# A change to a kernel

A Trainium2 kernel in raw Bass. Each change is traced through the code before it is run; then its result is given, and at the end why.

## The inputs

From the reference program:

~~~python
D_MODEL = 2048
BATCH = 1
SEQ = 256
DEPTH = 2
CHUNK = 64
NORM_EPS = 1e-6
NEG_INF = -1e30
A_HEADS = 16
A_KV_HEADS = 4
A_GROUP = A_HEADS // A_KV_HEADS
A_HEAD_DIM = 64
A_WINDOW = 128
A_WIN_CHUNKS = A_WINDOW // CHUNK
A_BAND = A_WIN_CHUNKS * CHUNK
REL_BUCKETS = 32
REL_MAX_DIST = 128
B_HEADS = 8
B_KEY_DIM = 128
B_VAL_DIM = 128
B_CONV = 4
LRU_WIDTH = D_MODEL
LRU_BLOCKS = 8
LRU_BLOCK_W = LRU_WIDTH // LRU_BLOCKS
LRU_C = 8.0
LRU_CONV = 4
D_FF = 4 * D_MODEL
N_EVEN = (DEPTH + 1) // 2
N_ODD = DEPTH // 2
A_Q = A_HEADS * A_HEAD_DIM
A_KV = A_KV_HEADS * A_HEAD_DIM
B_QK = B_HEADS * B_KEY_DIM
B_V = B_HEADS * B_VAL_DIM
B_CONV_CH = 2 * B_QK + B_V
EVEN_SPLITS = (A_Q, A_KV, A_KV, B_CONV_CH, B_V, B_HEADS, B_HEADS)
EVEN_IN = sum(EVEN_SPLITS)
EVEN_MIX = A_Q + B_V
kernel_name = 'hybrid_swa_gdn_rglru_block'
~~~

The reference program's inputs, by name, type and shape:

~~~text
x: float32 [1, 256, 2048]
norm_g: float32 [2, 4, 2048]
w_in_even: float32 [1, 2048, 5648]
w_out_even: float32 [1, 2048, 2048]
attn_sinks: float32 [1, 16]
rel_bias: float32 [32, 16]
gdn_conv_w: float32 [1, 4, 3072]
gdn_a_log: float32 [1, 8]
gdn_dt_bias: float32 [1, 8]
gdn_norm_g: float32 [1, 128]
w_in_odd: float32 [1, 2048, 4096]
w_out_odd: float32 [1, 2048, 2048]
rec_conv_w: float32 [1, 4, 2048]
rec_conv_b: float32 [1, 2048]
lru_gate_w: float32 [1, 2, 8, 256, 256]
lru_gate_b: float32 [1, 2, 2048]
lru_lambda: float32 [1, 2048]
w_up: float32 [2, 2048, 8192]
w_down: float32 [2, 8192, 2048]
~~~

## The kernel

This version passes the check below. Parts that the changes do not touch are left out, as marked.

~~~python
from contextlib import ExitStack
import concourse.bass as bass
from concourse import mybir
import numpy as np
ALU = mybir.AluOpType
ACT = mybir.ActivationFunctionType
AXX = mybir.AxisListType.X
F32 = mybir.dt.float32
F32R = mybir.dt.float32r
P = 128
T = 256
D = 2048
KT = D // P
EPS = 1e-6
NEG = -1e30
HEADS_A, KV_HEADS, DH = 16, 4, 64
HEADS_B = 8
C = 128
# ... lines 19 to 21 left out
LRU_C = 8.0
PAIR = 2
BW = 512
SLOTS = 4
BT = BW // P
EVEN_ATT, EVEN_G = 3, 3
PP_IN = D // (P * PAIR)
# ... lines 29 to 51 left out
REL = 384
LEVELS = 7
K_ID, K_ONES, K_TRI = 0, P, 2 * P
K_LEV = 3 * P
NCONST = K_LEV + LEVELS * P
def t5_onehot():
    rel = np.arange(REL) - (T - 1)
    n = np.abs(rel)
    large = 8 + (np.log(np.maximum(n, 1).astype(np.float32) / np.float32(8)) / np.float32(np.log(16.0))
                 * np.float32(8)).astype(np.int32)
    b = np.where(rel > 0, 16, 0) + np.where(n < 8, n, np.minimum(large, 15))
    return (np.arange(32)[:, None] == b[None, :]).astype(np.float32)
def shape_constants():
    i = np.arange(P)
    c = np.zeros((P, NCONST), np.float32)
    c[:, K_ID:K_ID + P] = np.eye(P)
    c[:, K_ONES:K_ONES + P] = 1.0
    c[:, K_TRI:K_TRI + P] = i[:, None] <= i[None, :]
    for l in range(LEVELS):
        s = 1 << l
        j, q = i[:, None], i[None, :]
# ... lines 73 to 79 stand in the diff
        sems = {}
        def S(name):
            if name not in sems:
                sems[name] = ctx.enter_context(nc.semaphore(name))
            return sems[name]
        ps = ctx.enter_context(nc.psum_tensor("ps", [P, 8, 512], F32))
        raw = sb("raw", [P, SLOTS, PAIR * BW])
        wH = sb("wH", [P, SLOTS, PAIR, BW], F32R)
        wL = sb("wL", [P, SLOTS, PAIR, BW], F32R)
        x = sb("x", [P, KT, T])
        xs = sb("xs", [P, KT, 2, T], F32R)
        lowp = sb("lowp", [P, 2, BT, T])
        cols = sb("cols", [P, NCOLS])
        con = sb("con", [P, NCONST])
        r_pre = sb("r_pre", [P, T])
        r_post = sb("r_post", [P, T])
        ssq = sb("ssq", [P, BT, T])
        sq = sb("sq", [P, BT, T])
        ident, ones, tri = (con[:, k:k + P] for k in (K_ID, K_ONES, K_TRI))
        def g_col(layer, which, k):
# ... lines 100 to 120 left out
        bias = view(x_words, 0, (HEADS_A, T))
# ... lines 122 to 125 left out
        brow = at(20 * T, REL)[0:HEADS_A]
        oh_sb = at(22 * T, REL)[0:32]
        rel_sb = at(24 * T - HEADS_A, HEADS_A)[0:32]
# ... lines 129 to 143 left out
        with ExitStack() as tmp:
# ... lines 145 to 153 left out
            lc = sb("lc", [P, 8, KT], where=tmp)
# ... lines 155 to 158 left out
        EARLY = KT // 2 - 2
        FIRST_SPLITS = {1: (0,), 3: (1,), 5: (2, 3)}
        def first_split(phase, b):
            return EARLY if phase in ("up00", "up10") and isinstance(b, int) and b == 0 else 0
# ... lines 163 to 182 left out
            def link(self, ins):
                ins.then_inc(self.sem, 1)
                self.n = self.n + 1
                self.eng.wait_ge(self.sem, self.n)
# ... lines 187 to 192 left out
        def rep(ap, n):
            return ap.unsqueeze(len(ap.shape)).to_broadcast(list(ap.shape) + [n])
        def tokens(ap):
            return ap.unsqueeze(1).to_broadcast([P, BT, T])
        def tiles(buf, i, n=BT):
            return buf[:, n * i:n * i + n] if isinstance(i, int) else buf[:, bass.ds(n * i, n)]
        def one(buf, i):
            return buf[:, i] if isinstance(i, int) else buf[:, bass.ds(i, 1)].rearrange("p o t -> p (o t)")
        def col(i):
            return cols[:, i:i + 1] if isinstance(i, int) else cols[:, bass.ds(i, 1)]
# ... lines 203 to 227 left out
        STATS = {"even_pre": 0, "even_post": 1, "mlp0_pre": 2, "mlp0_post": 3,
                 "odd_pre": 4, "odd_post": 5, "mlp1_pre": 6, "mlp1_post": 7}
        PRES = {"even": 0, "mlp0": 1, "odd": 2, "mlp1": 3}
        LAYER = {"even": 0, "mlp0": 0, "odd": 1, "mlp1": 1}
        WHICH = {"even": 0, "mlp0": 2, "odd": 0, "mlp1": 2}
        lam = cols[:, COL_LAM:COL_LAM + KT]
        @block.sync
        def _(sp):
            sp.dma_start(cols[:, :], cols_d).then_inc(S("cols_in"), 16)
            for i in range(SLOTS):
                sp.dma_start(x[:, 4 * i:4 * i + 4], x_d[:, 4 * i:4 * i + 4]).then_inc(S(f"x_in{i}"), 16)
                for j in ((0, 1), (2, 3), (), ())[i]:
                    sp.dma_start(raw[:, j], stream_d[j]).then_inc(S(f"raw_in{j}"), 16)
            with sp.Fori(1, TOTAL_PAIRS // SLOTS) as q:
                for i in range(SLOTS):
                    sp.wait_ge(S("lo_ready"), SLOTS * (q - 1) + i + 1)
                    sp.dma_start(raw[:, i], stream_d[bass.ds(SLOTS * q + i, 1)].rearrange("o p n -> (o p) n")
                                 ).then_inc(S(f"raw_in{i}"), 16)
            for i in range(4):
                sp.wait_ge(S("x_ready"), 3 * KT + 4 * i + 4)
                sp.dma_start(out_d[:, 4 * i:4 * i + 4], x[:, 4 * i:4 * i + 4]).then_inc(S("out_stored"), 16)
# ... lines 249 to 257 stand in the diff
                m = STATS[name]
                for i in (1, 2):
                    pool.wait_ge(S("squared"), 4 * m + i + 1)
                    if i > 1:
                        pool.wait_ge(S("squares_added"), 2 * m + 1)
                    nc.gpsimd.tensor_tensor(ssq[:, :, :], ssq[:, :, :], sq[:, :, :], ALU.add
# ... lines 264 to 275 stand in the diff
                pool.dma_start(ksw[DH * j:DH * j + DH, :, :], att[DH * (1 - j):DH * (1 - j) + DH, 8:10, :]
                               ).then_inc(S("ksw_in"), 16)
            for g in range(2):
                for l in range(LEVELS):
                    if l == 0:
                        pool.wait_ge(S("at_ready"), g + 1)
                    else:
                        pool.wait_ge(S("p_ready"), LEVELS * g + l)
                    if l == 1:
                        pool.wait_ge(S("xt0_ready"), g + 1)
                    mask = con[:, K_LEV + l * P:K_LEV + (l + 1) * P].unsqueeze(1).to_broadcast([P, 2 * HG, C])
                    nc.gpsimd.tensor_tensor(flat(MT), flat(At), mask, ALU.mult).then_inc(S("mt_ready"), 1)
            pool.wait_ge(S("o_ready"), 2)
            pool.dma_start(x[:, :, :], x_d).then_inc(S("x_back"), 16)
            for name in list(STATS)[1:]:
                add_squares(name)
        @block.scalar
        def _(act):
            chain = Chain(act, S("act_chain"))
            ACTIVATE = nc.scalar.activation
# ... lines 296 to 301 left out
            def splits(q, i, a, b):
                for k in range(a, b):
                    split(q, i + SLOTS + k)
            def copy_low(q, done, B, s):
                act.wait_ge(S("slots_free"), SLOTS * q + done + SLOTS)
                ACTIVATE(lowp[:, s], ps[:, 4 * s:4 * s + 4, T:2 * T], ACT.Copy).then_inc(S("low_copied"), 1)
            def square(name, i, src):
                m = STATS[name]
                if i == 0 and m > 0:
                    act.wait_ge(S("sum_ready"), m)
# ... lines 312 to 314 left out
            def std(name, out, s):
                m = STATS[name]
                act.wait_ge(S("sum_ready"), m + 1)
                if name.endswith("_post") is False and m > 0:
                    pass
                ACTIVATE(out[:, :], ps[:, 4 * s + 3, 0:T], ACT.Sqrt, scale=1.0 / D, bias=eps_col
                         ).then_inc(S("std_ready"), 1)
            def operand(name, q):
                n = PRES[name]
                for k in range(KT):
                    if name == "even":
                        act.wait_ge(S(f"x_in{k // 4}"), 16)
                        act.wait_ge(S("cols_in"), 16)
                    else:
                        act.wait_ge(S("x_ready"), KT * (n - 1) + k + 1)
                    ACTIVATE(xs[:, k, 0, :], x[:, k, :], ACT.Copy, scale=g_col(LAYER[name], WHICH[name], k)
                             ).then_inc(S("xH_ready"), 1)
                    for j in FIRST_SPLITS.get(k, ()) if name == "even" else ():
                        split(0, j)
                    if k % 2 == 1 and k > 4:
                        splits(q, 0, k // 2 - 2, k // 2 - 1)
# ... lines 336 to 347 stand in the diff
                    ACTIVATE(r_col, ps[:, 7, T:T + NCH], ACT.Sqrt, scale=1.0 / D, bias=eps_col
# ... lines 349 to 354 stand in the diff
                    act.wait_ge(S("max_ready"), kv + 1)
                for hh in (2 * part, 2 * part + 1):
                    for c in range(NCH):
                        a, n = (0, C) if c == 0 else (C, 2 * C)
                        u = 4 * c + hh
                        ACTIVATE(sc_[:, hh, a:a + n], sc_[:, hh, a:a + n], ACT.Exp, bias=sm_[:, 1, u:u + 1],
                                 accum_out=sm_[:, 2, u:u + 1]).then_inc(S("exp_done"), 1)
                if part == 1:
                    ACTIVATE(sm_[:, 3, :], sm_[:, 4, :], ACT.Exp).then_inc(S("exp_done"), 1)
            def probs_out(kv):
                act.wait_ge(S("pt_mm"), kv + 1)
                ACTIVATE(pT, ps[:, 0:4, 0:3 * C], ACT.Copy).then_inc(S("pt_ready"), 1)
            def att_high(kv):
                act.wait_ge(S("att_o"), kv + 1)
                ACTIVATE(ms[:, 2 * kv:2 * kv + 2, 0, :], ps[:, 0:2, 0:T], ACT.Copy).then_inc(S("aH_ready"), 1)
            def silu(g, part, convs):
                act.wait_ge(S("conv_done"), convs)
                buf = qkvs[g][:, 0:8] if part == 0 else qkvs[g][:, 8:12]
                ACTIVATE(buf, buf, ACT.Silu).then_inc(S("silu_done"), 1)
            def qk_squares(g):
# ... lines 375 to 421 left out
            for p in range(EVEN_G * PP_IN):
                splits(0, starts["even_q0"][0] + p, 0, 1)
# ... lines 424 to 469 left out
            for idx in range(Q1_PAIRS + 4 * OA_PAIRS):
                splits(0, starts["even_q1"][0] + idx, 0, 1)
# ... lines 472 to 484 left out
            def to_y(name, b, q, pairs, s, last):
                splits(q, 0, 0, pairs if not last else pairs - SLOTS)
                copy_low(q, pairs, 0, s)
            def out_phase(phase, name, pairs, q0, s0, squares=True, ends=False, extra={}):
                for b in range(4):
                    q = q0 + b * pairs // SLOTS
                    own = pairs - SLOTS if ends and b == 3 else pairs
                    final = squares and b == 3 and not ends
                    for p in range(own - final):
                        splits(q, 0, p, p + 1)
                        if b == 0 and p in extra:
                            extra[p]()
                    copy_low(q, pairs, 0, (s0 + b) % 2)
                    if squares:
                        if phase in SECOND:
                            act.wait_ge(S("y_ready"), 4 * SECOND[phase] + b + 1)
                        else:
                            act.wait_ge(S("sets_free"), starts[phase][1] + b + 3)
                        square(name + "_post", b, y[:, 4 * b:4 * b + 4])
                if squares:
                    std(name + "_post", r_post, s0)
                    if not ends:
                        splits(q, 0, pairs - 1, pairs)
            def up_phase(phase, name):
# ... lines 509 to 518 stand in the diff
                block_(0, s0)
                block_(1, 1 - s0)
                def two_(i):
                    for u in range(2):
                        block_(2 * i + 2 + u, (s0 + u) % 2)
                fori(act, chain, UP_BLOCKS // 2 - 1, 0, two_)
            def phase_args(phase):
                return starts[phase][0] // SLOTS, starts[phase][1] % 2
            for b in range(4):
                p = starts["even_ob"][0] + OB_PAIRS * b
                splits(0, p, 0, OB_PAIRS if b < 3 else OB_PAIRS - 1)
                act.wait_ge(S("yE_ready"), b + 1)
                square("even_post", b, yE[:, 4 * b:4 * b + 4])
            std("even_post", r_post, 0)
            splits(0, p, OB_PAIRS - 1, OB_PAIRS)
            def mlp(l, name, ends):
                operand(name, starts[f"up{l}0"][0] // SLOTS)
                up_phase(f"up{l}0", name)
                out_phase(f"down{l}0", name, PP_DOWN, *phase_args(f"down{l}0"), squares=False)
                up_phase(f"up{l}1", name)
                out_phase(f"down{l}1", name, PP_DOWN, *phase_args(f"down{l}1"), ends=ends)
            mlp(0, "mlp0", False)
            operand("odd", starts["odd_x"][0] // SLOTS)
            p0, B0 = starts["odd_x"]
            def xb_high(b):
                act.wait_ge(S("xb_ready"), b + 1)
                ACTIVATE(xbs[:, 4 * b:4 * b + 4, 0, :], xb[:, 4 * b:4 * b + 4], ACT.Copy).then_inc(S("xbH"), 1)
# ... lines 546 to 551 stand in the diff
                    if b == 1 and p == 1:
# ... lines 553 to 560 stand in the diff
                act.wait_ge(S("slots_free"), p0 + 10 * it + u + 1 + SLOTS)
                for j in range(4):
                    sig = ACTIVATE(gt[:, u, j], ps[:, 4 * s + j, 0:T], ACT.Sigmoid,
                                   bias=col(COL_GB + KT * (j // 2) + 4 * it + 2 * u + j % 2))
                sig.then_inc(S("gates_out"), 1)
            def decays(it):
                act.wait_ge(S("gates_out"), 2 * it + 3)
                for u in range(2):
                    for j in range(2):
                        c_ = lc[:, 2, 4 * it + 2 * u + j:4 * it + 2 * u + j + 1]
                        ACTIVATE(th[:, u, j], gt[:, u, j], ACT.Tanh, scale=c_)
                        ACTIVATE(av[:, u, j], gt[:, u, j], ACT.Exp, scale=c_).then_inc(S("a_ready"), 1)
                act.wait_ge(S("a_ready"), 4 * it + 4)
                ACTIVATE(qv[:, :, :, :], av[:, :, :, :], ACT.Square).then_inc(S("a_squared"), 1)
            def root(it):
                act.wait_ge(S("q_ready"), it + 1)
                ACTIVATE(qv[:, :, :, :], qv[:, :, :, :], ACT.Sqrt, scale=-1.0).then_inc(S("q_sqrt"), 1)
            def gelu(it):
                act.wait_ge(S("ge_ready"), it + 1)
                ACTIVATE(ge[:, :, :], ge[:, :, :], ACT.Gelu_apprx_tanh).then_inc(S("gelu_done"), 1)
# ... lines 581 to 583 left out
            for it in range(4):
                for p in range(10):
                    splits(0, p0 + 10 * it + p, 0, 1)
# ... lines 587 to 598 left out
                copy_low(0, p0 + 10 * (it + 1), 0, (B0 + 3 * it + 2) % 2)
# ... lines 600 to 603 left out
        def _(dve):
# ... lines 605 to 615 left out
                s = i % SLOTS
                dve.wait_ge(S("hi_ready"), SLOTS * q + i + 1)
                V.tensor_tensor(wL[:, s], raw[:, s].rearrange("p (k n) -> p k n", k=PAIR), wH[:, s].bitcast(F32),
                                ALU.subtract).then_inc(S("lo_ready"), 1)
            def splits(q, i, a, b):
                for k in range(a, b):
                    split(q, i + SLOTS + k)
            def add_parts(out, B, s):
                low = B + 1 if isinstance(B, int) and B < EVEN_ATT else B + 1 - NARROW
                dve.wait_ge(S("low_copied"), low)
                V.tensor_tensor(out, ps[:, 4 * s:4 * s + 4, 0:T], lowp[:, s], ALU.add).then_inc(S("sets_free"), 1)
                dve.wait_ge(S("sets_free"), B + 3)
            def rstd(name, buf):
                dve.wait_ge(S("std_ready"), STATS[name] + 1)
                link(V.reciprocal(buf[:, :], buf[:, :]))
            def operand(name, k):
                dve.wait_ge(S("xH_ready"), KT * PRES[name] + k + 1)
                V.scalar_tensor_tensor(out=xs[:, k, 1, :], in0=x[:, k, :], scalar=g_col(LAYER[name], WHICH[name], k),
                                       in1=xs[:, k, 0, :].bitcast(F32), op0=ALU.mult, op1=ALU.subtract
                                       ).then_inc(S("xL_ready"), 1)
# ... lines 636 to 643 stand in the diff
                                             r_post[:, :].unsqueeze(1).to_broadcast([P, 2, T]), ALU.mult))
                        for j in range(k, k + 2):
                            V.scalar_tensor_tensor(out=x[:, j, :], in0=y_[:, j, :],
                                                   scalar=g_col(LAYER[name], WHICH[name] + 1, j),
                                                   in1=x[:, j, :], op0=ALU.mult, op1=ALU.add
                                                   ).then_inc(S("x_ready"), 1)
# ... lines 650 to 655 stand in the diff
                for tap in taps:
                    for j in range(BT):
                        w = col(tap_col(tap) + k0 + j)
                        src = buf[:, j, tap:tap + T]
                        if tap == 0 and bias_col is None:
                            last = V.tensor_scalar(out[:, j], src, w, None, ALU.mult)
                        elif tap == 0:
                            last = V.tensor_scalar(out[:, j], src, w, col(bias_col + k0 + j), ALU.mult, ALU.add)
                        else:
                            last = V.scalar_tensor_tensor(out=out[:, j], in0=src, scalar=w, in1=out[:, j],
                                                          op0=ALU.mult, op1=ALU.add)
                    if tap < 3:
                        link(last)
                return last
            def log1p(w_, z, p, e, out):
                link(V.tensor_scalar_add(w_, e, 2.0))
                link(V.reciprocal(w_, w_))
                link(V.tensor_tensor(w_, w_, e, ALU.mult))
                link(V.tensor_tensor(z, w_, w_, ALU.mult))
                link(V.tensor_scalar(p, z, 1.0 / 15, None, ALU.mult))
                for k in (13, 11, 9, 7, 5, 3):
                    link(V.scalar_tensor_tensor(out=p, in0=p, scalar=1.0 / k, in1=z, op0=ALU.add, op1=ALU.mult))
                link(V.scalar_tensor_tensor(out=p, in0=p, scalar=1.0, in1=w_, op0=ALU.add, op1=ALU.mult))
                link(V.tensor_scalar(out, p, 2.0, None, ALU.mult))
            for k in range(KT):
                operand("even", k)
                for j in FIRST_SPLITS.get(k, ()):
                    split(0, j)
                if k % 2 == 1 and k > 4:
                    splits(0, 0, k // 2 - 2, k // 2 - 1)
            def att_block(b):
                part = att[:, 4 * b:4 * b + 4]
                add_parts(part, b, b % 2)
                if b == 0:
                    rstd("even_pre", r_pre)
                    dve.wait_ge(S("rcol_std"), 1)
                    link(V.reciprocal(r_col, r_col))
                last = V.tensor_tensor(part, part, tokens(r_pre[:, :]), ALU.mult)
                if b == EVEN_ATT - 1:
                    last.then_inc(S("att_done"), 1)
            for b in range(EVEN_ATT):
                for p in range(EARLY if b == 0 else 0, PP_IN):
                    splits(2 * b, 0, p, p + 1)
# ... lines 699 to 705 left out
            def conv_step(g, b, step, B, pairs_done):
                if step == 0:
# ... lines 708 to 710 left out
                    V.tensor_tensor(zp[:, :, 3:3 + T], narrow(B), tokens(r_pre[:, :]), ALU.mult
# ... lines 712 to 718 left out
            def logits(kv):
# ... lines 720 to 724 left out
                V.scalar_tensor_tensor(out=sc_[:, :, 0:C], in0=ps[:, 0:4, 0:C], scalar=float(DH) ** -0.5,
                                       in1=bias[:, hs, C:2 * C], op0=ALU.mult, op1=ALU.add)
                V.scalar_tensor_tensor(out=sc_[:, :, C:3 * C], in0=ps[:, 0:4, C:3 * C], scalar=float(DH) ** -0.5,
                                       in1=bias[:, hs, :], op0=ALU.mult, op1=ALU.add).then_inc(S("scores_used"), 1)
                dve.wait_ge(S("scores_used"), kv + 1)
            def maxima(kv):
# ... lines 731 to 733 left out
                sink = rows[:, 16 + 4 * kv:20 + 4 * kv].unsqueeze(1).to_broadcast([P, NCH, 4])
# ... lines 735 to 737 left out
                V.tensor_tensor(v2(4), v2(1), sink, ALU.add).then_inc(S("max_ready"), 1)
            def normalise(kv):
                sc_, sm_ = sc[:, kv % 2], sm[:, kv % 2]
                dve.wait_ge(S("exp_done"), 9 * kv + 9)
                link(V.tensor_tensor(sm_[:, 5, :], sm_[:, 2, :], sm_[:, 3, :], ALU.add))
# ... lines 743 to 770 left out
            def ba_inputs():
# ... lines 772 to 775 left out
                link(V.tensor_tensor(ab, ps[:, 0, 0:64].rearrange("p (c n) -> p c n", c=2)[:, :, 0:16],
                                     tok[:, 0:2, :], ALU.add))
                link(V.tensor_tensor(ab, ab, rep(r_col, 16), ALU.mult))
                dt_bias = rows[:, 0:8].unsqueeze(1).to_broadcast([P, NCH, HEADS_B])
                link(V.tensor_copy(ch(3), ab[:, :, 0:8]))
                link(V.tensor_tensor(ch(4), ab[:, :, 8:16], dt_bias, ALU.add))
                link(V.tensor_scalar(tok[:, 7, :], tok[:, 4, :], -1.0, None, ALU.mult))
                V.tensor_tensor(tok[:, 7, :], tok[:, 7, :], tok[:, 4, :], ALU.max).then_inc(S("ba_ready"), 1)
            def decay_logs():
# ... lines 785 to 788 left out
                log1p(tok[:, 8, :], tok[:, 9, :], tok[:, 10, :], tok[:, 6, :], tok[:, 11, :])
                link(V.scalar_tensor_tensor(out=tok[:, 11, :], in0=tok[:, 4, :], scalar=0.0, in1=tok[:, 11, :],
                                            op0=ALU.max, op1=ALU.add))
                dve.wait_ge(S("alog_exp"), 1)
                a_pos = tok[:, 12, 0:8].unsqueeze(1).to_broadcast([P, NCH, HEADS_B])
# ... lines 794 to 796 left out
            for p in range(EVEN_G * PP_IN):
                splits(0, p0 + p, 0, 1)
# ... lines 799 to 804 left out
            def gdn_step(g, n):
# ... lines 806 to 842 left out
                elif n == 6:
                    V.tensor_tensor(qd, qd, qkvs[g][:, 0:HG, C:2 * C], ALU.mult)
                    dve.wait_ge(S("dec_exp"), g + 1)
                    link(V.tensor_tensor(flat(dec), flat(dec), tri.unsqueeze(1).to_broadcast([P, 2 * HG, C]),
# ... lines 847 to 850 left out
                elif n == 8:
                    V.tensor_tensor(qk, banks(2), dec, ALU.mult).then_inc(S("qk_ready"), 1)
                    dve.wait_ge(S("mt_ready"), LEVELS * g + 1)
                    V.tensor_tensor(flat(XT), ident.unsqueeze(1).to_broadcast([P, 2 * HG, C]), flat(MT),
                                    ALU.subtract).then_inc(S("xt0_ready"), 1)
                elif n == 9:
                    dve.wait_ge(S("p_ready"), LEVELS * g + 1)
                    V.tensor_tensor(flat(X), ident.unsqueeze(1).to_broadcast([P, 2 * HG, C]), flat(banks(0)),
# ... lines 859 to 888 left out
            def gate_block(g, B, pairs_done):
                narrow_ready(B, pairs_done)
                V.tensor_tensor(gates_[g], narrow(B), tokens(r_pre[:, :]), ALU.mult).then_inc(S("sets_free"), 1)
# ... lines 892 to 899 left out
            for idx in range(Q1_PAIRS + 4 * OA_PAIRS):
                splits(0, p0 + idx, 0, 1)
# ... lines 902 to 918 left out
            for b in range(4):
                splits(0, p0 + OB_PAIRS * b, 0, OB_PAIRS if b < 3 else OB_PAIRS - 1)
                narrow_ready(B0 + b, p0 + OB_PAIRS * (b + 1))
                dst = yE[:, 4 * b:4 * b + 4]
                V.tensor_tensor(dst, dst, narrow(B0 + b), ALU.add).then_inc(S("sets_free"), 1)
                dve.wait_ge(S("sets_free"), B0 + b + 3)
                dve.sem_inc(S("yE_ready"), 1)
            def out_phase(phase, pairs, part=0, before_norm=False, ends=False, extra={}):
                q0, B0 = starts[phase][0] // SLOTS, starts[phase][1]
                for b in range(4):
                    s = (B0 + b) % 2
                    own = pairs - SLOTS if ends and b == 3 else pairs
                    for p in range(own - (b == 3 and before_norm and not ends)):
                        if b == 0 and p in extra:
                            extra[p]()
                        splits(q0 + b * pairs // SLOTS, 0, p, p + 1)
                    dst = y[:, 4 * b:4 * b + 4]
                    add_parts(dst if part == 0 else ev[:, :, :], B0 + b, s)
                    if part == 1:
                        V.tensor_tensor(dst, dst, ev[:, :, :], ALU.add).then_inc(S("y_ready"), 1)
                        dve.wait_ge(S("y_ready"), 4 * SECOND[phase] + b + 1)
            def up_phase(phase, name):
                q0, B0 = starts[phase][0] // SLOTS, starts[phase][1]
                n0 = UPS[phase] * UP_BLOCKS
                def block_(b, s):
                    splits(q0 + 2 * b, 0, first_split(phase, b), PP_IN)
                    add_parts(ev[:, :, :], B0 + b, s)
                    if isinstance(b, int) and b == 0 and UPS[phase] % 2 == 0:
                        rstd(name + "_pre", r_pre)
                    link(V.tensor_tensor(ev[:, :, :], ev[:, :, :], tokens(r_pre[:, :]), ALU.mult))
# ... lines 949 to 951 left out
                    V.tensor_tensor(tiles(hid, b)[:, :, 1, :], ev[:, :, :], tiles(hid, b)[:, :, 0, :].bitcast(F32),
                                    ALU.subtract).then_inc(S("hidL"), 1)
                s0 = B0 % 2
                block_(0, s0)
                block_(1, 1 - s0)
                def two_(i):
                    for u in range(2):
                        block_(2 * i + 2 + u, (s0 + u) % 2)
                fori(dve, chain, UP_BLOCKS // 2 - 1, 2, two_)
            def mlp(l, name, following):
                up_phase(f"up{l}0", name)
                out_phase(f"down{l}0", PP_DOWN)
                up_phase(f"up{l}1", name)
                out_phase(f"down{l}1", PP_DOWN, part=1, before_norm=True, ends=following is None)
                post(name, following, starts["odd_x"][0] // SLOTS)
            dve.wait_ge(S("x_back"), 16)
            post("even", "mlp0", starts["up00"][0] // SLOTS)
            mlp(0, "mlp0", "odd")
            splits(starts["odd_x"][0] // SLOTS, 0, EARLY, PP_IN)
# ... lines 971 to 981 stand in the diff
                if step == 0:
                    add_parts(zpo[:, :, 3:3 + T], Bx0 + b, (Bx0 + b) % 2)
                    if b == 0:
                        rstd("odd_pre", r_pre)
                    link(V.tensor_tensor(zpo[:, :, 3:3 + T], zpo[:, :, 3:3 + T], tokens(r_pre[:, :]), ALU.mult))
                if step < 4:
                    last = convolve(zpo, dst, lambda tap: COL_RCW + tap * KT, 4 * b, COL_RCB, taps=[step])
                    if step == 3:
                        last.then_inc(S("xb_ready"), 1)
                else:
                    dve.wait_ge(S("xbH"), b + 1)
                    V.tensor_tensor(xbs[:, 4 * b:4 * b + 4, 1, :], dst, xbs[:, 4 * b:4 * b + 4, 0, :].bitcast(F32),
                                    ALU.subtract).then_inc(S("xbL"), 1)
            CONV_AT = {0: 0, 1: 1, 2: 2, 3: 3, 6: 4}
            for b in range(4):
# ... lines 997 to 1002 stand in the diff
                add_parts(ge[:, :, :], Bg0 + it, (Bg0 + 3 * it + 2) % 2)
                V.tensor_tensor(ge[:, :, :], ge[:, :, :], tokens(r_pre[:, :]), ALU.mult).then_inc(S("ge_ready"), 1)
            def gated(it):
                dve.wait_ge(S("gelu_done"), it + 1)
                V.tensor_tensor(hv[:, :, :], hv[:, :, :], ge[:, :, :], ALU.mult).then_inc(S("hg_ready"), 1)
            def hg_low(it):
                dve.wait_ge(S("hgH"), it + 1)
                V.tensor_tensor(xbs[:, 4 * it:4 * it + 4, 1, :], hv[:, :, :],
                                xbs[:, 4 * it:4 * it + 4, 0, :].bitcast(F32), ALU.subtract).then_inc(S("hgL"), 1)
            for it in range(4):
                xt = xb[:, 4 * it:4 * it + 4].rearrange("p (u j) t -> p u j t", u=2)
                for p in range(10):
                    if it > 0 and p == 0:
                        gate_branch(it - 1)
                    elif it > 0 and p == 1:
                        gated(it - 1)
                    elif it > 0 and p == 3:
                        hg_low(it - 1)
                    if it == 0 and p in CONV_AT:
                        odd_conv(3, CONV_AT[p])
                    splits(0, pg0 + 10 * it + p, 0, 1)
# ... lines 1024 to 1026 left out
                    elif p == 4:
                        dve.wait_ge(S("a_squared"), it + 1)
                        V.scalar_tensor_tensor(out=qv[:, :, :, :], in0=qv[:, :, :, :], scalar=1.0, in1=th[:, :, :, :],
                                               op0=ALU.add, op1=ALU.mult).then_inc(S("q_ready"), 1)
                    elif p == 6:
                        dve.wait_ge(S("q_sqrt"), it + 1)
                        link(V.tensor_tensor(xt, xt, qv[:, :, :, :], ALU.mult))
                        for j in range(4):
                            last = V.tensor_tensor_scan(hv[:, j], av[:, j // 2, j % 2], xb[:, 4 * it + j], 0.0,
                                                        ALU.mult, ALU.add)
# ... lines 1037 to 1042 left out
        def _(pe):
            MM = nc.tensor.matmul
            chain = Chain(pe, S("pe_chain"))
            def pair(q, i, s, k0, operand, first, last, ready=None):
                slot = i % SLOTS
                pe.wait_ge(S("lo_ready"), SLOTS * q + i + 1)
                for kk in range(PAIR):
                    k = k0 + kk
                    if ready is not None:
                        ready(k)
                    xhl = operand[:, k] if isinstance(k, int) else operand[:, bass.ds(k, 1)].rearrange("p o a t -> p (o a) t")
# ... lines 1054 to 1059 left out
            def gate_block(it, u, q, i, s, k0):
                pe.wait_ge(S("xbL"), it + 1)
                pe.wait_ge(S("sets_free"), Bg0 + it + 1 + u)
                if u == 0:
                    pe.wait_ge(S("gates_out"), 2 * it + 1)
                pe.wait_ge(S("lo_ready"), SLOTS * q + i + 1)
                for kk in range(PAIR):
                    xhl = xbs[:, bass.ds(k0 + kk, 1)].rearrange("p o a t -> p (o a) t")
                    for j in range(BT):
                        w_ = slice(j * P, (j + 1) * P)
                        MM(ps[:, 4 * s + j, 0:T], wH[:, i % SLOTS, kk, w_], xhl[:, 0, :], start=kk == 0, stop=False)
                        MM(ps[:, 4 * s + j, 0:T], wH[:, i % SLOTS, kk, w_], xhl[:, 1, :], start=False, stop=False)
                        mm = MM(ps[:, 4 * s + j, 0:T], wL[:, i % SLOTS, kk, w_], xhl[:, 0, :], start=False,
                                stop=kk == PAIR - 1)
                mm.then_inc(S("slots_free"), 1)
            def whole_block(q, i0, B, s, pairs, operand, ready=None, stat=None, k0=0):
                pe.wait_ge(S("sets_free"), B + 1)
                for p in range(pairs):
                    if stat is not None and p == pairs - 1:
                        sums(stat, 1 - s)
# ... lines 1080 to 1085 stand in the diff
                pe.wait_ge(S("squared"), 4 * m + 4)
                for j in range(BT):
                    mm = MM(ps[:, 4 * s + 3, 0:T], ones, sq[:, j], start=False, stop=j == BT - 1)
                mm.then_inc(S("sum_ready"), 1)
                for c in range(NCH) if name == "even_pre" else ():
                    for j in range(2 * BT):
                        part = (ssq, sq)[j // BT][:, j % BT, C * c:C * c + C]
                        mm = MM(ps[:, 7, T + c:T + c + 1], part, ones[:, 0:1], start=j == 0, stop=j == 2 * BT - 1)
                if name == "even_pre":
                    mm.then_inc(S("col_sums"), 1)
            def narrow_pair(p, B, k0, operand, first, last):
                slot = p % SLOTS
                if first:
                    pe.wait_ge(S("sets_free"), B + 1)
                pe.wait_ge(S("lo_ready"), p + 1)
                for kk in range(PAIR):
                    for j in range(BT):
                        out, w_ = narrow(B)[:, j], slice(j * P, (j + 1) * P)
                        xh, xl = operand[:, k0 + kk, 0, :], operand[:, k0 + kk, 1, :]
                        MM(out, wH[:, slot, kk, w_], xh, start=first and kk == 0 and j % 2 == 0, stop=False)
                        MM(out, wH[:, slot, kk, w_], xl, start=False, stop=False)
                        mm = MM(out, wL[:, slot, kk, w_], xh, start=False, stop=last and kk == PAIR - 1 and j % 2 == 1)
                mm.then_inc(S("slots_free"), 1)
# ... lines 1109 to 1115 stand in the diff
                whole_block(2 * b, 0, b, b % 2, PP_IN, xs)
            def scores(kv):
                if kv == 0:
                    pe.wait_ge(S("ksw_in"), 32)
                    pe.wait_ge(S("vtok_ready"), 1)
                elif kv == 1:
                    pe.wait_ge(S("scores_used"), 1)
                else:
                    pe.wait_ge(S("aL_ready"), kv - 1)
                for hh in range(4):
                    p0 = DH * (hh % 2)
                    src = att[:, 8 + kv // 2] if kv % 2 == hh % 2 else ksw[:, kv // 2]
                    q_ = att[p0:p0 + DH, 2 * kv + hh // 2]
                    MM(ps[:, hh, 0:C], q_[:, 0:C], src[p0:p0 + DH, 0:C], start=True, stop=True)
                    mm = MM(ps[:, hh, C:3 * C], q_[:, C:2 * C], src[p0:p0 + DH, 0:T], start=True, stop=True)
                mm.then_inc(S("scores"), 1)
            def transposes(kv):
                pe.wait_ge(S("probs"), kv + 1)
                if kv < 3:
                    pe.wait_ge(S("scores_used"), kv + 2)
# ... lines 1136 to 1179 left out
            def spread(ap):
                return ap.to_broadcast([P, P])
# ... lines 1182 to 1309 left out
            def out_phase(phase, pairs, operand, ready, stat=None):
                q0, B0 = starts[phase][0] // SLOTS, starts[phase][1]
                s0 = B0 % 2
                def two_(i):
                    for u in range(2):
                        b = 2 * i + u
                        whole_block(q0 + b * (pairs // SLOTS), 0, B0 + b, (s0 + u) % 2, pairs, operand, ready)
                fori(pe, chain, 2, 0, two_)
                if stat is not None:
                    sums(stat, s0)
            def behind(phase, name, blocks):
                q0, B0 = starts[phase][0] // SLOTS, starts[phase][1]
                s0 = B0 % 2
                whole_block(q0, 0, B0, s0, PP_IN, xs, xs_ready(name), name + "_pre")
                pe.wait_ge(S("std_ready"), STATS[name + "_pre"] + 1)
                whole_block(q0 + 2, 0, B0 + 1, 1 - s0, PP_IN, xs)
                def two_(i):
                    for u in range(2):
                        b = 2 * i + 2 + u
                        whole_block(q0 + 2 * b, 0, B0 + b, (s0 + u) % 2, PP_IN, xs)
                fori(pe, chain, blocks // 2 - 1, 0, two_)
            def up_rest(phase):
                q0, B0 = starts[phase][0] // SLOTS, starts[phase][1]
                s0 = B0 % 2
                def two_(i):
                    for u in range(2):
                        b = 2 * i + u
                        whole_block(q0 + 2 * b, 0, B0 + b, (s0 + u) % 2, PP_IN, xs)
                fori(pe, chain, UP_BLOCKS // 2, 0, two_)
            def hid_ready(phase):
                return lambda k: pe.wait_ge(S("hidL"), UPS[phase] * UP_BLOCKS + k // BT + 1) if k % BT == 0 else None
# ... lines 1341 to 1361 left out
def kernel(**inputs):
# ... lines 1363 to 1373 left out
    even = np.concatenate([we[:, c:c + BW] for c in first_cols], axis=1)
# ... lines 1375 to 1379 left out
    parts = [stream(even), stream(weo[:ka]), stream(weo[ka:])]
# ... lines 1381 to 1405 left out
    args = [nc.dram_tensor(n, v.shape, mybir.dt.from_np(v.dtype), kind="ExternalInput").ap()
            for n, v in arrays.items()]
    args.append(nc.dram_tensor("out_t", (P, KT, T), F32, kind="ExternalOutput").ap())
# ... lines 1409 to 1411 left out
~~~

## The check

Each version is built for the chip and then run in the instruction-level simulator with its race detector on. The run must end, and the outputs must be finite and agree with the reference within bounds. A version can fail by a data race, a semaphore race, a deadlock, NaN or inf, wrong values, a read of memory that it has not written, or a refusal by the build. The simulator fills memory that was never written with NaN and refuses most reads of bytes that still belong to an earlier tile. The race detector takes semaphore waits and drains, with what follows from them, as order. Queue order serves between TensorE's matmuls and transposes, except in the row-tile case below; on another engine it does not order a compute instruction's write after an earlier compute instruction's read, whatever the distance. It also counts as data races, when nothing orders them, two engines on one PSUM bank and 32-partition quadrant, reads included; two matmuls from different row tiles of one tiling mode into one bank and quadrant; and two Pool instructions in which different Q7 cores both read or both write the same 16 partitions, the cores being counted from each operand's start partition. A wait on an engine's compute instruction covers its earlier compute instructions. Most reads of SBUF or PSUM bytes last written under another tensor's name are refused, padding included.

## Change 1, to the kernel above

~~~diff
--- before.py
+++ after.py
@@ -73,7 +73,7 @@
         c[:, K_LEV + l * P:K_LEV + (l + 1) * P] = (q // s == j // s + 1) & (q // (2 * s) == j // (2 * s))
     return c
 def trunk(nc, x_d, stream_d, ba_d, cols_d, rows_d, rel_bias_d, const_d, onehot_d, out_d):
-    bias_rows_d = nc.dram_tensor("bias_rows", (P, HEADS_A, REL), F32).ap()
+    bias_rows_d = nc.dram_tensor("bias_rows", (HEADS_A, REL), F32).ap()
     with ExitStack() as ctx:
         def sb(name, shape, dt=F32, where=ctx):
             return where.enter_context(nc.sbuf_tensor(name, shape, dt))
@@ -249,9 +249,9 @@
             sp.wait_ge(S("out_stored"), 64)
         @block.gpsimd
         def _(pool):
-            pool.dma_start(con[:, :], const_d).then_inc(S("con_in"), 16)
             pool.dma_start(rel_sb, rel_bias_d).then_inc(S("rel_in"), 16)
             pool.dma_start(oh_sb, onehot_d).then_inc(S("rel_in"), 16)
+            pool.dma_start(con[:, :], const_d).then_inc(S("con_in"), 16)
             pool.dma_start(ba_w, ba_d).then_inc(S("ba_in"), 16)
             pool.dma_start(rows, rows_d).then_inc(S("rows_in"), 16)
             def add_squares(name):
@@ -264,12 +264,11 @@
                                             ).then_inc(S("squares_added"), 1)
             add_squares("even_pre")
             pool.wait_ge(S("brow_ready"), 1)
-            pool.dma_start(bias_rows_d.rearrange("p h m -> h p m"),
-                           brow.unsqueeze(1).to_broadcast([HEADS_A, P, REL])).then_inc(S("bias_stored"), 16)
+            pool.dma_start(bias_rows_d, brow).then_inc(S("bias_stored"), 16)
             pool.wait_ge(S("bias_stored"), 16)
             pool.wait_ge(S("xL_ready"), KT)
             pool.wait_ge(S("squared"), 4)
-            skew = bass.AP(bias_rows_d.tensor, T - 1 - C, [[HEADS_A * REL - 1, P], [REL, HEADS_A], [1, T]])
+            skew = bass.AP(bias_rows_d.tensor, T - 1 - C, [[-1, P], [REL, HEADS_A], [1, T]])
             pool.dma_start(bias, skew).then_inc(S("bias_in"), 16)
             pool.wait_ge(S("att_done"), 1)
             for j in range(2):
@@ -336,12 +335,11 @@
                     if k % 4 == 3:
                         square(name + "_pre", k // 4, x[:, k - 3:k + 1, :])
             act.wait_ge(S("eps_ready"), 1)
+            operand("even", 0)
             act.wait_ge(S("brow_mm"), 1)
             ACTIVATE(brow, ps[0:HEADS_A, 7, 0:REL], ACT.Copy).then_inc(S("brow_ready"), 1)
-            operand("even", 0)
             for b in range(EVEN_ATT):
-                splits(2 * b, 0, EARLY if b == 0 else 0, PP_IN)
-                copy_low(2 * b, PP_IN, b, b % 2)
+                splits(2 * b, 0, EARLY if b == 0 else 0, PP_IN - 1)
                 if b == 0:
                     std("even_pre", r_pre, 1)
                     act.wait_ge(S("col_sums"), 1)
@@ -349,6 +347,8 @@
                              ).then_inc(S("rcol_std"), 1)
                     act.wait_ge(S("ba_in"), 16)
                     ACTIVATE(ba_s[:, :, 0, :], ba_w, ACT.Copy).then_inc(S("baH_ready"), 1)
+                splits(2 * b, 0, PP_IN - 1, PP_IN)
+                copy_low(2 * b, PP_IN, b, b % 2)
             def exps(kv, part):
                 sc_, sm_ = sc[:, kv % 2], sm[:, kv % 2]
                 if part == 0:
@@ -509,10 +509,11 @@
                 q0, B0 = starts[phase][0] // SLOTS, starts[phase][1]
                 n0 = UPS[phase] * UP_BLOCKS
                 def block_(b, s):
-                    splits(q0 + 2 * b, 0, first_split(phase, b), PP_IN)
-                    copy_low(q0 + 2 * b, PP_IN, 0, s)
+                    splits(q0 + 2 * b, 0, first_split(phase, b), PP_IN - 1)
                     if isinstance(b, int) and b == 0 and UPS[phase] % 2 == 0:
                         std(name + "_pre", r_pre, 1 - s)
+                    splits(q0 + 2 * b, 0, PP_IN - 1, PP_IN)
+                    copy_low(q0 + 2 * b, PP_IN, 0, s)
                     act.wait_ge(S("relu_done"), n0 + b + 1)
                     ACTIVATE(tiles(hid, b)[:, :, 0, :], ev[:, :, :], ACT.Copy).then_inc(S("hidH"), 1)
                 s0 = B0 % 2
@@ -546,6 +547,8 @@
             for b in range(4):
                 s = (B0 + b) % 2
                 for p in range(EARLY if b == 0 else 0, PP_IN):
+                    if b == 0 and p == PP_IN - 1:
+                        std("odd_pre", r_pre, 1 - s)
                     splits(0, p0 + PP_IN * b + p, 0, 1)
                     if b > 0 and p == 5:
                         xb_high(b - 1)
@@ -553,8 +556,6 @@
                         act.wait_ge(S("lam_abs"), 1)
                         ACTIVATE(lc[:, 5, :], lc[:, 4, :], ACT.Exp, scale=-1.0).then_inc(S("lam_exp"), 1)
                 copy_low(0, p0 + PP_IN * (b + 1), 0, s)
-                if b == 0:
-                    std("odd_pre", r_pre, 1 - s)
             p0, B0 = starts["odd_g"]
             def sigmoids(it, u):
                 s = (B0 + 3 * it + u) % 2
@@ -636,8 +637,6 @@
             def post(name, following, q):
                 y_ = yE if name == "even" else y
                 rstd(name + "_post", r_post)
-                if following is not None:
-                    splits(q, -1, 0, 1)
                 for k in range(0, KT + 2, 2):
                     if k < KT:
                         link(V.tensor_tensor(y_[:, k:k + 2], y_[:, k:k + 2],
@@ -650,6 +649,8 @@
                     if k > 0 and following is not None:
                         operand(following, k - 2)
                         operand(following, k - 1)
+                        if k == 2:
+                            splits(q, -1, 0, 1)
                         if k > 4:
                             splits(q, 0, k // 2 - 3, k // 2 - 2)
             def convolve(buf, out, tap_col, k0, bias_col=None, taps=range(4)):
@@ -971,11 +972,12 @@
             V.memset(zpo[:, :, 0:3], 0.0)
             link(V.tensor_scalar(lc[:, 3, :], lam, -1.0, None, ALU.mult))
             V.tensor_tensor(lc[:, 4, :], lc[:, 3, :], lam, ALU.max).then_inc(S("lam_abs"), 1)
-            dve.wait_ge(S("lam_exp"), 1)
-            log1p(lc[:, 2, :], lc[:, 6, :], lc[:, 7, :], lc[:, 5, :], lc[:, 4, :])
-            link(V.scalar_tensor_tensor(out=lc[:, 4, :], in0=lc[:, 3, :], scalar=0.0, in1=lc[:, 4, :],
-                                        op0=ALU.max, op1=ALU.add))
-            link(V.tensor_scalar(lc[:, 2, :], lc[:, 4, :], -LRU_C, None, ALU.mult))
+            def lambda_column():
+                dve.wait_ge(S("lam_exp"), 1)
+                log1p(lc[:, 2, :], lc[:, 6, :], lc[:, 7, :], lc[:, 5, :], lc[:, 4, :])
+                link(V.scalar_tensor_tensor(out=lc[:, 4, :], in0=lc[:, 3, :], scalar=0.0, in1=lc[:, 4, :],
+                                            op0=ALU.max, op1=ALU.add))
+                link(V.tensor_scalar(lc[:, 2, :], lc[:, 4, :], -LRU_C, None, ALU.mult))
             px0, Bx0 = starts["odd_x"]
             def odd_conv(b, step):
                 dst = xb[:, 4 * b:4 * b + 4]
@@ -997,6 +999,8 @@
                 for p in range(PP_IN if b > 0 else 0):
                     if p in CONV_AT:
                         odd_conv(b - 1, CONV_AT[p])
+                    if b == 2 and p == 5:
+                        lambda_column()
                     splits(0, px0 + PP_IN * b + p, 0, 1)
             pg0, Bg0 = starts["odd_g"]
             def gate_branch(it):
@@ -1080,6 +1084,9 @@
                     pair(q, i0 + p, s, k0 + PAIR * p, operand, p == 0, p == pairs - 1, ready)
             def sums(name, s):
                 m = STATS[name]
+                if m == 0:
+                    pe.wait_ge(S("con_in"), 16)
+                    pe.wait_ge(S("brow_ready"), 1)
                 pe.wait_ge(S("squares_added"), 2 * m + 2)
                 for j in range(BT):
                     MM(ps[:, 4 * s + 3, 0:T], ones, ssq[:, j], start=j == 0, stop=False)
@@ -1109,7 +1116,6 @@
             xs_ready = lambda name: (lambda k: pe.wait_ge(S("xL_ready"), KT * PRES[name] + k + 1))
             pe.wait_ge(S("rel_in"), 32)
             MM(ps[0:HEADS_A, 7, 0:REL], rel_sb, oh_sb, start=True, stop=True).then_inc(S("brow_mm"), 1)
-            pe.wait_ge(S("con_in"), 16)
             whole_block(0, 0, 0, 0, PP_IN, xs, xs_ready("even"), "even_pre")
             pe.wait_ge(S("rcol_std"), 1)
             for b in range(1, EVEN_ATT):
~~~

### Trace

1. The diff in order.
 - `bias_rows_d` shrinks from (P, 16, 384) to (16, 384).
 - Pool DMA order: `con` moves behind `rel_sb` and `oh_sb` (`con_in`, `rel_in`).
 - The `brow` store becomes one [16, 384] copy; `skew` gets partition step -1 (`bias_stored`, `bias_in`).
 - ACT: `operand("even", 0)` moves before the `brow` copy out of bank 7.
 - ACT even blocks: splits stop at `PP_IN - 1`; `std`, the `r_col` Sqrt and `baH` follow; then come the last split and `copy_low`.
 - ACT `up_phase` and `odd_x`: `std` moves before the last split and `copy_low`.
 - DVE `post`: `splits(q, -1, 0, 1)` moves to k == 2.
 - DVE: the lambda column work (`lc`, `lam_exp`) moves to b == 2, p == 5.
 - PE: `sums` for m == 0 waits for `con_in` and `brow_ready`; the early `con_in` wait goes.

2. Does `skew` stay inside the smaller tensor and read the same values? The offset is T-1-C = 127. Partition p, head h, element t reads 127 - p + 384h + t. At p=127, h=0, t=0 it is 0. At p=0, h=15, t=255 it is 127+5760+255 = 6142, and the tensor has 6144 elements. The old address was 127 + p(6144-1) + 384h + t, which is copy p at the same place, since all copies were equal. For the middle case p=64, h=7, t=100 both give row element 163 of head 7. Every element is written by the store, and `pool.wait_ge(S("bias_stored"), 16)` stands before the read, as the Trainium skill's DMA page asks of a dependent DMA. The Trainium skill does not say that a DRAM source may not step backwards.

3. Is `con` read before it lands? The first printed PE use is `ones` in `sums("even_pre", 1)`, now behind `pe.wait_ge(S("con_in"), 16)`. The later DVE and Pool uses of `tri`, `ident` and the masks come after PE results that follow this wait. The two `rel_in` DMAs need the full 32, which PE waits for.

4. Can moving the `brow` copy hang ACT or PE? `operand("even", 0)` splits up to k=15, i.e. k//2-2 = 5, producing pair 4+5 = 9. That needs pair 5 consumed. PE runs pairs 0 to 6 of `whole_block` without `brow_ready`, and stops only in `sums` at p == 7. ACT leaves `operand`, meets `brow_mm` (already raised) and raises `brow_ready`. There is no cycle. Bank 7, read by the `brow` copy, is next written by `sums`, after that wait.

5. Can `std` before the last split hang? ACT does split k=6 (pair 10), which needs pair 6 consumed; PE issues pair 6 before `sums`. `sums` needs `squares_added` 2, from Pool, which needs `squared` only. Then `sum_ready` rises, `std` runs, and split k=7 (pair 11) waits for pair 7, which follows `sums`. DVE waits on `hi_ready` for pair 11 and does not hold PE's pair 7. The count closes, and likewise for up00, up10 and odd_x.

6. Does the moved `std("even_pre", r_pre, 1)` have bank 7 to itself? It waits `act.wait_ge(S("sum_ready"), m + 1)`, i.e. 1, and reads `ps[:, 4 * s + 3, 0:T]`, bank 7, on all 128 partitions. On PE, `sums` does `mm.then_inc(S("sum_ready"), 1)` after the last accumulation. It then goes on for `even_pre` with `MM(ps[:, 7, T + c:T + c + 1], part, ones[:, 0:1], ...)`, for c = 0 and 1 and j = 0 to 7: sixteen more matmuls into bank 7, all four quadrants. Only after them comes `mm.then_inc(S("col_sums"), 1)`.

7. Does anything earlier on ACT already cover those sixteen? The last waits before `std` are inside split k=6, whose slot frees with pair 6, issued before `sums`. The `brow_mm` wait is earlier still. ACT waits for `col_sums` only after `std`, for `r_col`.

8. Does PE wait for ACT between the two? After `sum_ready` there is no `pe.wait_ge` before the column sums. `pe.wait_ge(S("rcol_std"), 1)` comes after the whole block.

9. What ordered them before? `copy_low(0, PP_IN, 0, 0)` stood ahead of `std`, with `act.wait_ge(S("slots_free"), SLOTS * q + done + SLOTS)`. That count covers pair 7, which PE issues after all of `sums`, column sums included. Matmuls complete in program order by the Trainium skill's TensorE page, so that wait covered them. The hunk puts `copy_low` behind `std`, and with it the last split, whose own `slots_free` wait has the same count, so the cover goes.

10. Do the disjoint columns (0:256 against 256:258) save it? The Trainium skill's PSUM page says two engines on one bank and quadrant collide even at disjoint columns, and the check counts a read against a write. The sixteen matmuls and the ACT read are unordered, so step 6 leads to a race.

11. Do the other moved `std` calls share this? For `mlp0_pre`, `odd_pre` and `mlp1_pre`, `sums` ends at `sum_ready`. PE then writes the other bank set in pair 7, and `behind` waits for `std_ready` before block 1. Those are ordered.

12. `post`: at k == 2, `operand(following, 0)` and `operand(following, 1)` need `xH_ready`, which ACT raises from `x_ready`. Pair 3 is split next and pair 4 at k = 6, so `lo_ready` keeps its order. PE's pair 0 needs only xL 0 and 1, already issued. ACT's half of pair 3 precedes its `operand`.

13. Lambda column: ACT raises `lam_exp` at b == 1, p == 1, long before DVE's b == 2, p == 5. `decays` reads `lc[:, 2]` after `xb_high(2)` at b == 3, p == 5, which waits for `xb_ready` 3, raised by DVE at b == 3, p == 3. The links complete the column before that.

14. Weighing: the data path, the DRAM rearrangement and the semaphore counts hold. The one fault is bank 7 in the first block: ACT's Sqrt read after `sum_ready` against the column-sum matmuls that follow that increment. The missing order exists on every schedule, and it comes in the first block. The forecast is a data race reported as a PSUM bank conflict between TensorE and ScalarE.

Verdict before the run: it fails with a data race (chance of passing: 4 in 100).

### Result

The version was refused by the build.

~~~text
ValueError: I-138: neuron-cc cannot compile the DMA traced at kernel.py:272. Its source access pattern on bias_rows is [[-1, 128], [384, 16], [1, 256]] ([step, count] in elements, after Bass reshaped it to match the other side), starting at element 127. Dim 0 has a step of -1, and only a later dim may step backwards through DRAM. Issue one DMA for each step of dim 0, or copy in forward order and reorder afterwards (a matmul with a flipped identity reverses the partitions of finite values).
  line 1416, in kernel: r = _run(nc, [arrays], core_ids=[0])
~~~

## Trying a fix

The message refuses the `skew` source: on `bias_rows` it is [[-1, 128], [384, 16], [1, 256]] from element 127, and dim 0 may not step backwards. The change replaced `HEADS_A * REL - 1` by `-1`, since a single copy of the rows leaves no positive step. Bounds were never at issue. A repair must give each partition p its start 127 - p without a negative dim 0. One DMA per partition does so and keeps the small tensor and single store; restoring 128 copies would undo them. `bias_in` should still rise by 16 only once everything landed, as left-out waits likely expect 16. Steps 6 to 10 hold as a second fault: `std("even_pre", r_pre, 1)` reads bank 7 beside the column sums, so the `col_sums` wait belongs before it.

~~~diff
--- before.py
+++ after.py
@@ -269,6 +269,10 @@
             pool.wait_ge(S("xL_ready"), KT)
             pool.wait_ge(S("squared"), 4)
-            skew = bass.AP(bias_rows_d.tensor, T - 1 - C, [[-1, P], [REL, HEADS_A], [1, T]])
-            pool.dma_start(bias, skew).then_inc(S("bias_in"), 16)
+            for p in range(P):
+                if p == P - 1:
+                    pool.wait_ge(S("bias_part"), 16 * (P - 1))
+                skew = bass.AP(bias_rows_d.tensor, T - 1 - C - p, [[REL, 1], [REL, HEADS_A], [1, T]])
+                pool.dma_start(bias[p:p + 1, :, :], skew
+                               ).then_inc(S("bias_in" if p == P - 1 else "bias_part"), 16)
             pool.wait_ge(S("att_done"), 1)
             for j in range(2):
@@ -342,6 +346,6 @@
                 splits(2 * b, 0, EARLY if b == 0 else 0, PP_IN - 1)
                 if b == 0:
+                    act.wait_ge(S("col_sums"), 1)
                     std("even_pre", r_pre, 1)
-                    act.wait_ge(S("col_sums"), 1)
                     ACTIVATE(r_col, ps[:, 7, T:T + NCH], ACT.Sqrt, scale=1.0 / D, bias=eps_col
                              ).then_inc(S("rcol_std"), 1)
~~~

Every source now steps forward, with starts from 127 down to 0. Partitions 0 to 126 are covered by the full 2032 before the last DMA is issued, so `bias_in` at 16 covers all of `bias`. PE reaches `col_sums` without waiting for ACT, so the moved wait closes the race without a cycle. The new risks are the number of Pool DMAs, one more semaphore, and a fault in left-out overlays that the refusal hid; passing is the likelier outcome. Chance of passing: 77 in 100.

The patched version passed the check.

The run confirms that forward DMAs with the moved `col_sums` wait pass; neither hunk was tested alone, and nothing ran on a chip. For the check the patch cures the refusal, keeping the small tensor and single store but giving up the single skew DMA for 128. "leaves no positive step" holds only for rows stored forwards. That left-out waits expect 16 was a guess. "PE reaches `col_sums` without waiting for ACT" is false as written: on the way PE waits, among others, for `brow_ready` and `squared` in `sums`. ACT raises what PE needs there before it comes to the moved wait, so there is still no cycle.

## Why change 1 failed

The deciding rule comes from the build's message: a DMA's DRAM source may not step backwards in dim 0. Before the change, 128 copies of the rows protected the skewed read: its partition step of `HEADS_A * REL - 1` = 6143 went one copy of 6144 elements on and one element back, so it was positive.

The second fault rests on the check's rule that two engines on one PSUM bank and quadrant, reads included, need an order between them. `copy_low` and the last split ahead of `std` used to supply it.

On a chip. The build refuses this version, so no program exists and nothing reaches a chip.

The trace in hindsight. Step 2 went wrong. It checked bounds, values and the store's wait, then took having found no rule against a backward step in dim 0 as permission for one. The printed clue was the old form: 128 DRAM copies and a step of `HEADS_A * REL - 1`, a layout whose effect is a forward skew. The step should have been left open as a build risk, ranked before anything met at run time. Step 14 carried the mistake on: it said that the DRAM rearrangement holds and that bank 7 is the one fault, so its forecast of a data race missed the refusal by the build.

Steps 6 to 10 named a second fault, and under the printed rules it stands. No run showed it: the build refused the failing version first, and the patched version already had `act.wait_ge(S("col_sums"), 1)` ahead of `std`, which covers the column sums.

To carry over. When a DMA reads DRAM through a hand-built access pattern, as where one copy of some rows replaces replicated rows and a forward skew, check the sign of the dim 0 step as well as the bounds: the build refused a DRAM source whose dim 0 steps by -1.
